# A change to a kernel

A Trainium2 kernel in raw Bass. Each change is traced through the code before it is run; then its result is given, and at the end why.

## The inputs

From the reference program:

~~~python
D_MODEL = 1024
BATCH = 1
SEQ = 256
DEPTH = 2
MEM_TOKENS = 256
GRID_W = 64
A_HEADS = 4
A_HEAD_DIM = D_MODEL // 8
A_WIDTH = A_HEADS * A_HEAD_DIM
A_CONV = 5
A_CHUNK = 128
B_HEADS = 8
B_HEAD_DIM = D_MODEL // 16
B_WIDTH = B_HEADS * B_HEAD_DIM
NA_ROWS = 8
NA_COLS = 16
C_HEADS = 8
C_HEAD_DIM = D_MODEL // 16
C_WIDTH = C_HEADS * 2 * C_HEAD_DIM
Q_BLOCK = 128
X_HEADS = 4
X_HEAD_DIM = D_MODEL // X_HEADS
FFN_HIDDEN = -(-8 * D_MODEL // (3 * 256)) * 256
ROPE_THETA = 10000.0
LN_EPS = 1e-5
DEEPNORM_ALPHA = (2 * DEPTH) ** 0.25
DEEPNORM_BETA = (8 * DEPTH) ** -0.25
N_EVEN = (DEPTH + 1) // 2
N_ODD = DEPTH // 2
EVEN_IN = 4 * A_WIDTH + 4 * A_HEADS + 3 * B_WIDTH
STATE_NEG = -1e30
CTX_LEN = 256
HEAD_DIM = 64
GROUP_W = D_MODEL // 4
N_HEADS = GROUP_W // HEAD_DIM
N_KV_HEADS = N_HEADS // 2
GQ = N_HEADS // N_KV_HEADS
KV_W = N_KV_HEADS * HEAD_DIM
IN_W = 5 * GROUP_W + 2 * (GROUP_W + 2 * KV_W)
SHORT_CONV = 3
CONF_CONV = 31
WINDOW = 128
N_EXPERTS = 16
EPS = 1e-6
def setup_inputs(seed=0):
    out = dict(first_inputs(seed))
    for name, value in second_inputs(seed + 1).items():
        if name != "x":
            out[name + "_2"] = value
    return out
def setup_inputs(seed=0):
    import zlib
    import numpy as np
    out = dict(_drawn_inputs(seed))
    spreads = {}
    factors = {'even_rpb': 8.0,
     'odd_lambda': 7.376,
     'odd_subln_g': 7.491,
     'ada_b_2': 3.68,
     'norm1_g_2': 8.0,
     'norm2_g_2': 45.183,
     'conv_b_b_2': 64.0,
     'conv_ln_g_2': 200.0,
     'conv_ln_b_2': 200.0,
     'sink_2': 8.0,
     'q_norm_g_2': 189.024,
     'k_norm_g_2': 64.0,
     'final_g_2': 200.0,
     'conv_b_w_2': 3.478}
    for name, (base, spread) in spreads.items():
        noise = np.random.default_rng([zlib.crc32(name.encode()), seed]).standard_normal(out[name].shape)
        drawn = base * np.exp(spread * noise) if base else spread * noise
        out[name] = __import__('jax').numpy.asarray(drawn.astype(out[name].dtype))
    for name, factor in factors.items():
        out[name] = (out[name] * factor).astype(out[name].dtype)
    return out
~~~

## The kernel

This version passes the check below. Parts that the changes do not touch are left out, as marked.

~~~python
import math
from contextlib import ExitStack
import numpy as np
import concourse.bass as bass
from concourse import mybir
F32 = mybir.dt.float32
F32R = mybir.dt.float32r
ALU = mybir.AluOpType
ACT = mybir.ActivationFunctionType
AX = mybir.AxisListType
P = 128
D = 1024
KC = D // P
SEQ = 256
T2 = SEQ // P
DEPTH = 2
A_HEADS, A_CONV = 4, 5
B_HEADS = 8
GRID_W, NA_ROWS, NA_COLS = 64, 8, 16
# ... lines 20 to 22 left out
FFN = 2816
FC = FFN // P
ALPHA = (2 * DEPTH) ** 0.25
# ... lines 26 to 36 left out
UK, UN = 4, 512
RING = 12
# ... lines 39 to 48 left out
for _name, _n in (("ident", 128), ("rot32", 128), ("rot16", 128), ("blk64", 128), ("ones", 128), ("cos1", 256),
                  ("sin1", 256), ("cos2", 256), ("sin2", 256), ("mlmask", 1024), ("winmask", 512),
                  ("namask", 64), ("iota", 32), ("sel4", 512)):
    CONSTS[_name] = (_at, _n)
# ... lines 53 to 59 stand in the diff
          "aff", "top", "out_dma", "ab_in", "logit_max", "router_in", "u_in2", "uvar", "ssq2", "short", "ssq_act", "cleared")
def weight_plan(w):
    units = []
    def block(key, mat, n0, n1, kc=KC):
# ... lines 64 to 66 left out
    def matrix(key, mat, kc=KC):
# ... lines 68 to 79 left out
    for layer in range(DEPTH):
# ... lines 81 to 95 left out
    for layer in range(DEPTH):
# ... lines 97 to 109 left out
    def mark(self, kind, key, n=1):
        self.count[kind] = self.count.get(kind, 0) + n
        assert (kind, key) not in self.seen, (kind, key)
# ... lines 113 to 115 left out
def build(nc, w, out, table, stop=None):
# ... lines 117 to 121 left out
    unit_at, n = {}, 0
    for key, _ in units:
        unit_at[key] = n
        n += 1 if key[0] != "experts" else len(moe_units(key[1])) * (NE // experts_per_group(key[1]))
    with ExitStack() as ctx:
# ... lines 127 to 134 left out
        ring, ring_r = both("ring", [P, RING, UK, UN])
# ... lines 136 to 141 left out
        xT, xT_r = both("xT", [P, KC, 2 * SEQ])
        arena, arena_r = both("arena", [P, 15488])
        stats = sb("stats", [P, 4, 2, 6])
        mv = sb("mv", [P, 4, 2])
        std = sb("std", [P, 4])
        rstd = sb("rstd", [P, 4])
# ... lines 148 to 151 left out
        bank = [ctx.enter_context(nc.psum_tensor(f"bank{i}", [P, 512], F32)) for i in range(8)]
        def aff_of(seqs):
            return aff[:, :, 0:seqs, 0:NE].rearrange("p t s e -> p s t e")
        def con(name):
            at, n = CONSTS[name]
            return const[:, at:at + n]
        def col(name, i=0, n=1):
            return cols[:, COLS[name][0] + i:COLS[name][0] + i + n]
        def area(at, *shape, of=arena):
            n = int(np.prod(shape))
            v = of[:, at:at + n]
            if len(shape) == 1:
                return v
            names = "abcd"[:len(shape)]
            return v.rearrange(f"p ({' '.join(names)}) -> p {' '.join(names)}", **dict(zip(names, shape)))
        ident = con("ident")
        decay = [area(1024, 2, 2, 256), area(3072, 2, 2, 256)]
        nab = area(4096, T2, B_HEADS, 256)
        ln_row = area(4096, 2, D)
# ... lines 171 to 183 left out
        qT = area(8192, 8, SEQ)
        kT = area(10240, 8, SEQ)
# ... lines 186 to 192 stand in the diff
        g2, g3 = (x[0:4, t, :].rearrange("p (s k) -> p s k", k=SEQ) for t in (2, 3))
        g_in, g_forget, g_c, g_tmp = g2[:, 0:2], g2[:, 2:4], g3[:, 0:2], g3[:, 2:4]
# ... lines 195 to 235 left out
        S = {k: sem(k) for k in EVENTS}
# ... lines 237 to 239 left out
        bank_full = [sem(f"bank_full{i}") for i in range(8)]
# ... lines 241 to 244 left out
        dve_step = sem("dve_step")
        act_step = sem("act_step")
        pool_step = sem("pool_step")
        def signal(kind, key, n=1):
            marks.mark(kind, key, n)
            return S[kind], n
        def after(kind, key):
            return S[kind], marks.value(kind, key)
        def slot_of(u):
            if u < first2:
                return RAW_AT + u % RAW_SLOTS, raw_in[u % RAW_SLOTS], 16 * (u // RAW_SLOTS + 1)
            v = u - first2
            return v % RING, ring_in[v % RING], 16 * (v // RING + 1)
        def wide_of(slot):
            return ring[:, slot].rearrange("p a b -> p (a b)").rearrange("p (c n) -> p c n", c=2)
        def hi_of(u):
            return ring_r[:, HI_AT + place[u] % HI_SLOTS]
        def hid_T(c):
            return (hT_hi[0][:, c] if c < 16 else hT_hi[1][:, c - 16]), hT_lo[:, c]
        fills, filled, halves_read = {}, [0] * 8, [0]
        last_fill, last_reader, last_out = [None], {}, {}
        def full(key):
            b, n = fills[key]
            return bank_full[b], n
        def freed(key):
            return bank_free[fills[key][0]], 1
        def bank_of(key):
            return bank[fills[key][0]]
# ... lines 273 to 317 left out
        def _(pe):
            def open_bank(key, b):
                fills[key] = (b, filled[b] + 1)
                if filled[b]:
                    pe.wait_ge(bank_free[b], filled[b])
                filled[b] += 1
                return bank[b]
            dense = [0]
# ... lines 326 to 331 stand in the diff
                return ring[:, slot]
            def w_block(key, kc=KC):
                halves = [weights(key + (h,)) for h in range(-(-kc // UK))]
                return lambda c: halves[c // UK][:, c % UK]
            def filled_now(key):
                b, n = fills[key]
                last_fill[0] = (bank_full[b], n)
                return bank_full[b], 1
            def read(key, n):
                for h in range(n):
# ... lines 342 to 349 stand in the diff
                pe.matmul(dst, w_lo, v_hi, start=False, stop=False)
                return pe.matmul(dst, w_hi, v_lo, start=False, stop=last)
            def half_through(key, h, mm):
# ... lines 353 to 367 stand in the diff
                            mm.then_inc(*filled_now(key + ("out", j)))
# ... lines 369 to 388 stand in the diff
                    b = dense_bank(key + ("out", t))
                    for c in range(KC):
                        mm = pe.matmul(b[:, :], src(c, t), wb(c), start=(c == 0), stop=(c == KC - 1))
                    mm.then_inc(*filled_now(key + ("out", t)))
                read(key, 2)
            def to_T(key, rows, tiles):
                for t in tiles:
                    for h in range(2):
                        b = dense_bank(key + (t, h))
                        for c in range(4):
                            mm = pe.transpose(b[:, P * c:P * c + P], rows(t)[:, (4 * h + c) * P:(4 * h + c + 1) * P], ident)
                        mm.then_inc(*filled_now(key + (t, h)))
            def x_parts(c):
                return x_hi[:, c], x_lo[:, c]
            def m_parts(c):
                return m_hi[:, c], m_lo[:, c]
            def y_parts(c):
                return x_hi[:, c], y1_lo[:, c]
            def scores(u):
                parts = 1 if u["keys"] == 256 else 2
                for part in range(parts):
# ... lines 410 to 417 left out
                    mm.then_inc(bank_full[fills[("s",) + u["key"] + (part,)][0]], 1)
# ... lines 419 to 476 left out
            mm.then_inc(bank_full[7], 1)
            def mlstm_scores(h):
# ... lines 479 to 482 left out
                mm.then_inc(bank_full[6], 1)
                if h == 0:
                    pe.wait_ge(*after("silu", 7))
# ... lines 486 to 488 left out
                mm.then_inc(bank_full[4 + h % 2], 1)
# ... lines 490 to 502 left out
                turn(u)
                values(u)
# ... lines 505 to 517 stand in the diff
                    b = bank_of(key)
                else:
                    b = open_bank(key, 5 + g) if g else dense_bank(key)
                ws = [weights(key + (h, j)) for j in range(4)]
                for k in range(UK):
# ... lines 523 to 527 left out
                else:
                    mm.then_inc(*filled_now(key))
                for j in range(4):
                    last_reader[unit_at[key + (h, j)]] = last_fill[0] if h else (half_read, halves_read[0])
            def ada_T(l, g):
# ... lines 533 to 536 left out
                mm.then_inc(*filled_now(("modsT", l, g)))
            out_proj(("even_out",))
            for layer in range(DEPTH):
                if layer == 1:
                    pe.wait_ge(*after("xT", (2, T2 - 1, 1)))
# ... lines 542 to 556 stand in the diff
                            h = u["n"]
                            b = open_bank(("s",) + u["key"] + (m,), (4, 2)[h % 2] + m)
                            for t in range(2):
                                mm = pe.matmul(b[:, 256 * t:256 * t + 256], half(qT, h, m)[:, t * P:t * P + P],
                                               half(kT, h, m), start=True, stop=True)
                            mm.then_inc(*filled_now(("s",) + u["key"] + (m,)))
                    def square_sums(u):
                        pe.wait_ge(*after("ssq", u["n"]))
                        b = open_bank(("ss", u["n"]), u["n"] % 2)
                        pe.matmul(b[:, 0:SEQ], con("ones"), raw[:, u["n"] % 2, :], start=True, stop=True)\
                          .then_inc(*filled_now(("ss", u["n"])))
# ... lines 568 to 578 left out
                    pe.wait_ge(*after("y_lo", ("diff", C_HEADS - 1)))
                    out_proj(("odd_out",))
                n0 = 3 * layer
# ... lines 582 to 590 stand in the diff
                    project_T(("mem_q", layer, b), x_parts)
                if layer == 0:
                    pe.wait_ge(*after("sc_silu", 0))
                ada_rows(layer, 0, 0)
                pe.wait_ge(*after("proj", ("mem_q", layer, 1, "out", 1)))
# ... lines 596 to 600 left out
                pe.wait_ge(*after("xT", (n0 + 1, T2 - 1, 1)))
                for b in range(-(-FFN // UN)):
                    width = min(UN, FFN - b * UN)
                    project_T(("gate", layer, b), x_parts, width)
                    project_T(("up", layer, b), x_parts, width)
                    if b < 4:
# ... lines 607 to 615 stand in the diff
                return
            for layer in range(DEPTH):
                seqs = 2 if layer == 0 else 1
                n_tok = SEQ * seqs
                tiles = range(2 * seqs)
                def gate_rows_of(kind):
                    for s in range(seqs):
                        pe.wait_ge(*after("diag", (layer, kind, s)))
                        for h in range(2):
                            b = dense_bank(("gbc", layer, kind, s, h))
                            pe.matmul(b[:, :], con("ones"), diag[:, 4 * h:4 * h + 4, :].rearrange("p a b -> p (a b)"),
                                      start=True, stop=True).then_inc(*filled_now(("gbc", layer, kind, s, h)))
                def hidden_T(kind, ts, use=None):
                    for t in ts:
                        pe.wait_ge(*after("xhat", (layer, kind, t)))
                    for c in range(KC):
# ... lines 632 to 634 left out
                        mm.then_inc(*filled_now(("h", layer, kind, c)))
                        if use and c >= 3:
                            use(c - 3)
                    if use:
                        for c in range(KC - 3, KC):
                            mm = use(c)
                        mm.then_inc(*filled_now(("logits", layer)))
                hidden_T(0, range(4))
                pe.wait_ge(*after("hT", (layer, 0, KC - 2)))
                pe.wait_ge(*after("hT_odd", (layer, 0, KC - 1)))
# ... lines 645 to 751 left out
                def product(i, bi, dst, src):
# ... lines 753 to 807 left out
        def _(sp):
# ... lines 809 to 822 left out
            for key, view in units:
# ... lines 824 to 858 left out
                elif before is not None:
                    sp.wait_ge(*last_reader[before])
                sp.dma_start(ring[:, slot, 0:view.shape[1], 0:view.shape[2]], view).then_inc(loaded, 16)
                u += 1
            for t in range(T2):
                sp.wait_ge(*after("x_ready", (5 if stop else "final", t)))
# ... lines 865 to 867 left out
        def _(pool):
# ... lines 869 to 873 left out
            def norm_rows_in(i):
                if i == 0:
                    pool.wait_ge(*after("oT", ("na", B_HEADS - 1)))
                else:
                    for t in range(T2):
                        pool.wait_ge(*after("x_ready", (i - 1, t)))
                for k, name in enumerate(("ln_g", "ln_b")):
                    pool.dma_start(ln_row[:, k, :], w[name][i // 3, i % 3].partition_broadcast(P))\
                        .then_inc(*signal("ln_row_in", (i, k), 16))
            def place_of(*key):
                return place[unit_at[key]] + HI_SLOTS - 1
            at = {place_of("even_out", 0, 0): 0, place_of("mem_q", 0, 0, 0): 1, place_of("gate", 0, 0, 0): 2,
                  place_of("odd_in", 0, 0): 3, place_of("mem_q", 1, 0, 0): 4, place_of("gate", 1, 0, 0): 5}
            for i, u in enumerate(split_units):
# ... lines 888 to 894 stand in the diff
                                       w["rpb_windows"][:, :, ROWS - 1 - r:2 * ROWS - 1 - r, :]).then_inc(*signal("nab_in", r, 16))
                if i in at:
# ... lines 897 to 902 left out
            for t in range(T2):
                pool.wait_ge(*after("x_ready", (4, t)))
            pool.dma_start(x[:, 2:4, :], w["ctx_2"][0].rearrange("(t p) d -> p t d", p=P)).then_inc(*signal("ctx_in", 0, 16))
            steps = [0]
            def link(ins):
                steps[0] += 1
                ins.then_inc(pool_step, 1)
                pool.wait_ge(pool_step, steps[0])
# ... lines 911 to 917 left out
            for layer in range(DEPTH):
# ... lines 919 to 921 left out
                if layer == 1:
                    pool.wait_ge(*after("x2", (0, 1, 3)))
# ... lines 924 to 944 left out
        def _(act):
            steps = [0]
            def link(ins):
                steps[0] += 1
                ins.then_inc(act_step, 1)
                act.wait_ge(act_step, steps[0])
            split, hold = [0], [len(split_units)]
            def split_through(n):
                while split[0] < min(n + 1, hold[0]):
                    i = split[0]
                    u = split_units[i]
                    kc, n_col = units[u][1].shape[1:]
# ... lines 957 to 962 left out
            def follow(block_key, last=True):
                h = 0
                while block_key + (h,) in unit_at:
                    more = block_key + (h + 1,) in unit_at
                    if more or last:
                        split_through(place[unit_at[block_key + (h,)]] + HI_SLOTS)
                    h += 1
            def evac(key, dst, func=ACT.Copy):
# ... lines 971 to 975 left out
                src = bank_of(key)[:, 0:int(np.prod(dst.shape[1:]))]
                if len(dst.shape) == 3:
                    src = src.rearrange("p (a b) -> p a b", a=dst.shape[1])
# ... lines 979 to 982 left out
            def done(kind, key):
                act.sem_inc(*signal(kind, key))
            def to_T(key, event, dst, t):
                for h in range(2):
                    act.wait_ge(*full(key + (h,)))
                    act.activation(dst[:, 4 * h:4 * h + 4, t * P:t * P + P], bank_of(key + (h,))[:, :].rearrange("p (a b) -> p a b", a=4),
                                   ACT.Copy).then_inc(*signal("xT_hi", event + (h,)))
# ... lines 990 to 1004 left out
            def exps(u, scale_in=True):
                parts = 1 if u["keys"] == 256 else 2
# ... lines 1007 to 1010 left out
                for t in range(2):
                    if u["bias"] is None:
                        key = ("s",) + u["key"] + (0 if parts == 1 else t,)
                        act.wait_ge(*full(key))
                        src = bank_of(key)[:, 0:512] if parts == 2 else bank_of(key)[:, 256 * t:256 * t + 256]
                        scale = u["scale"]
                    else:
                        src, scale = pr[:, t, :], 1.0
# ... lines 1019 to 1070 left out
            for c in range(8):
                act.wait_ge(*after("conv", c))
                act.activation(qkT[:, c, :], qkT[:, c, :], ACT.Silu).then_inc(*signal("silu", c))
# ... lines 1074 to 1097 left out
            for layer in range(DEPTH):
                if layer == 1:
                    act.wait_ge(*after("lam_sums", 0))
                    link(act.activation(lam[:, 2:4], lam[:, 0:2], ACT.Exp))
# ... lines 1102 to 1119 stand in the diff
                            evac(("odd_in", b, "out", t), v_rows[:, t, 512 * (b - 4):512 * (b - 4) + 512])
                            done("proj", ("odd_in", b, "out", t))
                    def diff_exps(u):
                        act.wait_ge(*after("nmax", u["key"]))
                        for m in range(2):
# ... lines 1125 to 1129 left out
                            act.sem_inc(*freed(key))
                        done("probs_exp", u["key"])
                    def diff_out(u):
# ... lines 1133 to 1138 left out
                        act.sem_inc(*freed(key))
# ... lines 1140 to 1148 left out
                    act.activation(dvar, dvar, ACT.Sqrt).then_inc(*signal("rstd", "diff"))
# ... lines 1150 to 1181 left out
                for k in range(FC // 2):
# ... lines 1183 to 1189 left out
                    act.sem_inc(*freed(key))
                    done("silu", (layer, k))
                    if key == last_out[key[:-2]]:
                        follow(("gate", layer, b))
                        follow(("up", layer, b))
                        for i in range(2 * b, k + 1):
# ... lines 1196 to 1202 stand in the diff
                                act.wait_ge(*full(("modsT", layer, 0)))
                            elif layer:
                                act.wait_ge(*full(("modsT", 0, 1)))
# ... lines 1206 to 1211 left out
            def squares_of(layer, kind, ts):
                mine = scalar_tiles(layer, kind, ts)
                if (layer, kind) == (0, 0):
                    act.wait_ge(*after("ctx_in", 0))
                    act.wait_ge(*after("var", (5, T2 - 1)))
                for t in mine:
                    if (layer, kind, t) == (0, 0, 0):
                        act.wait_ge(*after("x_ready", (5, 0)))
                    if kind == 1:
                        act.wait_ge(*after("x2", (layer, 0, t)))
                    elif layer:
                        act.wait_ge(*after("x2", (0 if layer == 1 else DEPTH - 1, 1, t)))
                    ins = act.activation(xhat[:, t, :], x[:, t, :], ACT.Square, accum_out=mv[:, t, 0:1])
                ins.then_inc(*signal("ssq_act", (layer, kind)))
            for layer in range(DEPTH):
# ... lines 1227 to 1301 left out
                act.activation(std[:, 0:len(tiles)], mv[:, 0:len(tiles), 1], ACT.Sqrt).then_inc(*signal("rstd", ("u", layer)))
# ... lines 1303 to 1317 left out
                with act.Fori(0, NE // G) as i:
                    for nb in range(2):
                        act.wait_ge(m["quarters"], 12 * i + 4)
                        act.activation(moe_silu[:, nb, :], bank[nb][:, :], ACT.Silu).then_inc(m["silu"], 1)
                    act.wait_ge(m["g_full"], i + 1)
                    n = P * len(tiles)
                    act.activation(moe_g[:, 0:n], bank[4][:, 0:n], ACT.Copy).then_inc(m["g_sb"], 1)
                    for nb in range(2):
                        act.wait_ge(m["ht_full"], 2 * i + nb + 1)
                        act.activation(moe_hT[:, 4 * nb:4 * nb + 4, :].rearrange("p a b -> p (a b)"), bank[4 + nb][:, :], ACT.Copy)\
                           .then_inc(m["ht_sb"], 1)
                    for nb in range(2):
                        act.wait_ge(m["quarters"], 12 * i + 12)
                        act.activation(moe_y[:, 512 * nb:512 * nb + 512], bank[4 + nb][:, :], ACT.Copy).then_inc(m["y_sb"], 1)
            squares_of("final", 0, range(T2))
            act.wait_ge(*after("ssq2", ("final", 0)))
            act.activation(std[:, 0:2], mv[:, 0:2, 1], ACT.Sqrt).then_inc(*signal("rstd", "final"))
        @block.vector
        def _(dve):
            steps = [0]
            def link(ins):
                steps[0] += 1
                ins.then_inc(dve_step, 1)
                dve.wait_ge(dve_step, steps[0])
            def done(kind, key):
                dve.sem_inc(*signal(kind, key))
            def drop(key):
                dve.sem_inc(*freed(key))
            def ada_T(l, g):
                key = ("modsT", l, g)
                dve.wait_ge(*full(key))
                src = bank_of(key)[:, :].rearrange("p (q j r) -> p j q r", q=4, j=4)[:, :, :, 0:2]
                at = COLS["ada_b"][0] + 48 * l + 16 * g
                bias = cols[:, at:at + 16].rearrange("p (j q) -> p j q", j=4).unsqueeze(3).to_broadcast([P, 4, 4, 2])
# ... lines 1352 to 1376 stand in the diff
                    src = bank_of(key + (h,))[:, :].rearrange("p (a b) -> p a b", a=4)
                    at = (slice(None), slice(4 * h, 4 * h + 4), slice(t * P, t * P + P))
                    link(dve.tensor_tensor(lo[at], src, hi[at], ALU.subtract))
                    drop(key + (h,))
# ... lines 1381 to 1384 left out
            def maxima(u):
                parts = 1 if u["keys"] == 256 else 2
# ... lines 1387 to 1389 left out
                for part in range(parts):
# ... lines 1391 to 1393 left out
                    src = bank_of(key)[:, :].rearrange("p (t k) -> p t k", k=u["keys"])
                    if u["bias"] is not None:
# ... lines 1396 to 1400 left out
                        src = pr[:, ts, :]
# ... lines 1402 to 1419 left out
            def output(u, gate=None):
                key = ("o",) + u["key"]
                dve.wait_ge(*full(key))
                for i, (y, p0) in enumerate(u["y"]):
                    src = bank_of(key)[p0:p0 + y.shape[0], 256 * i:256 * i + 256]
                    if gate is not None:
                        link(dve.tensor_tensor(y, src, gate, ALU.mult))
                        src = y
                    if u["parts"] is not None:
                        hi, lo = u["parts"][i]
# ... lines 1430 to 1446 left out
            def gates():
                dve.wait_ge(*after("gate_b_in", 0))
                dve.wait_ge(*after("xT", ("mem", T2 - 1, 1)))
                for kind, dst in ((0, g_in), (1, g_forget)):
                    dve.wait_ge(*full(("gates", kind)))
                    src = bank_of(("gates", kind))[0:4, :].rearrange("p (d k) -> p d k", d=2)
# ... lines 1453 to 1456 left out
                dve.scalar_tensor_tensor(g_tmp, g_forget, -1.0, g_forget, ALU.mult, ALU.max).then_inc(*signal("gate_abs", 0))
                dve.wait_ge(*after("gate_exp", 0))
                dve.tensor_scalar(g_tmp, g_tmp, 1.0, None, ALU.add).then_inc(*signal("gate_ln1", 0))
# ... lines 1460 to 1486 left out
                link(dve.tensor_scalar(qkT[:, c, :], qk_pad[:, c, 0:SEQ], col("conv", c), None, ALU.mult))
                for j in range(1, A_CONV):
                    ins = dve.scalar_tensor_tensor(qkT[:, c, :], qk_pad[:, c, j:j + SEQ], col("conv", 8 * j + c), qkT[:, c, :],
                                                   ALU.mult, ALU.add)
# ... lines 1491 to 1534 left out
            dve.wait_ge(*after("proj", "a_o"))
# ... lines 1536 to 1551 left out
            for layer in range(DEPTH):
                n0 = 3 * layer
                if layer == 1:
# ... lines 1555 to 1559 left out
                    link(ins)
                    done("lam_sums", 0)
                    dve.wait_ge(*after("lam_exps", 0))
# ... lines 1563 to 1576 stand in the diff
                            key = ("s",) + u["key"] + (k,)
                            dve.wait_ge(*full(key))
                            link(dve.tensor_reduce(small[:, m, 12 + 2 * k:14 + 2 * k],
                                                   bank_of(key)[:, :].rearrange("p (t k) -> p t k", t=2), AX.X, ALU.max))
# ... lines 1581 to 1607 left out
                    dve.wait_ge(*after("rstd", "diff"))
# ... lines 1609 to 1612 left out
                    for h in range(C_HEADS):
                        dve.wait_ge(*after("y_hi", ("diff", h)))
                        dve.tensor_tensor(y1_lo[:, h], y1T[:, h, :], x_hi[:, h], ALU.subtract).then_inc(*signal("y_lo", ("diff", h)))
# ... lines 1616 to 1618 left out
                residual_norm(n0 + 1, ("mem_o", layer))
                norm_T(n0 + 1)
                for k in range(FC // 2):
# ... lines 1622 to 1636 stand in the diff
                residual_norm(n0 + 2, ("down", layer))
                if layer == 0:
                    norm_T(n0 + 2)
# ... lines 1640 to 1652 left out
            def norm_rows(layer, kind, ts):
# ... lines 1654 to 1661 left out
                dve.wait_ge(*after("rstd", ("n2", layer, kind) if layer != "final" else "final"))
# ... lines 1663 to 1671 left out
            for layer in range(DEPTH):
# ... lines 1673 to 1750 left out
                for nb in range(2):
                    for t in tiles:
# ... lines 1753 to 1756 left out
                        xs = x[:, t, 512 * nb:512 * nb + 512]
# ... lines 1758 to 1813 left out
                def rows_in(i):
                    for h in range(2):
                        dve.wait_ge(m["xg_full"], 2 * i + h + 1)
                        for s in range(seqs):
                            shape = [P, 4, G, CAP]
                            src = bank[6 + h][:, :].rearrange("p (c e s k) -> p c e s k", c=4, e=G, s=seqs)[:, :, :, s, :]
                            tmp, dst = (v[:, 4 * h:4 * h + 4, :].rearrange("p c (e s k) -> p c e s k", e=G, s=seqs)[:, :, :, s, :] for v in (moe_tmp, moe_x))
# ... lines 1821 to 1855 left out
                    dve.tensor_tensor(x[:, t, :], x[:, t, :], a, ALU.add).then_inc(*signal("x2", (layer, 1, t)))
                dve.wait_ge(*after("x2", (layer, 1, tiles[-1])))
# ... lines 1858 to 1863 left out
def consts():
# ... lines 1865 to 1870 left out
    for name, r in (("rot32", 32), ("rot16", 16)):
        m = np.zeros((P, P), np.float32)
        lo = p[(p // r) % 2 == 0]
# ... lines 1874 to 1894 left out
    kc = np.arange(GRID_W)[None]
# ... lines 1896 to 1902 left out
def layout(a):
# ... lines 1904 to 1907 left out
    parts = {
# ... lines 1909 to 1937 left out
~~~

## The check

Each version is built for the chip and then run in the instruction-level simulator with its race detector on. The run must end, and the outputs must be finite and agree with the reference within bounds. A version can fail by a data race, a semaphore race, a deadlock, NaN or inf, wrong values, a read of memory that it has not written, or a refusal by the build. The simulator fills memory that was never written with NaN and refuses most reads of bytes that still belong to an earlier tile. The race detector takes semaphore waits and drains, with what follows from them, as order. Queue order serves between TensorE's matmuls and transposes, except in the row-tile case below; on another engine it does not order a compute instruction's write after an earlier compute instruction's read, whatever the distance. It also counts as data races, when nothing orders them, two engines on one PSUM bank and 32-partition quadrant, reads included; two matmuls from different row tiles of one tiling mode into one bank and quadrant; and two Pool instructions in which different Q7 cores both read or both write the same 16 partitions, the cores being counted from each operand's start partition. A wait on an engine's compute instruction covers its earlier compute instructions. Most reads of SBUF or PSUM bytes last written under another tensor's name are refused, padding included.

## Change 1, to the kernel above

~~~diff
--- before.py
+++ after.py
@@ -53,7 +53,7 @@
     _at += _n
 NCONST = _at
 EVENTS = ("const_in", "ident_in", "cols_in", "gate_b_in", "gate_w_in", "sink_in", "x_in", "mem_in", "ctx_in", "nab_in", "ln_row_in", "final_row_in", "xT", "proj",
-          "var", "rstd", "x_ready", "x2", "conv", "silu", "gate_abs", "gate_exp", "gate_ln1", "gate_ln",
+          "var", "rstd", "x_ready", "x_half", "x2", "conv", "silu", "gate_abs", "gate_exp", "gate_ln1", "gate_ln",
           "gate_rows", "gate_cols", "decay", "decay_exp", "nmax", "probs", "probs_exp",
           "probsT", "oT", "rope_out", "sq", "rms", "hid", "lam_in", "lam_sums", "lam_exps", "zero", "ssq", "sc_silu",
           "mods_rows", "mods", "diag", "gates_bc", "u_in", "uconv", "u_norm", "yb", "xhat", "hT", "hT_odd", "aff_exp", "w_hi", "w_lo", "xT_hi", "y_hi", "y_lo", "h_full", "h_hi", "gate_w_hi",
@@ -186,7 +186,6 @@
         v_rows = area(12288, T2, D)
         raw = area(14336, 2, SEQ)
         rcos = area(14848, 2, SEQ)
-        hT = area(8192, FC, SEQ)
         hT_lo = area(8192, FC, SEQ, of=arena_r)
         hT_hi = [area(0, 16, SEQ, of=arena_r), area(6144, FC - 16, SEQ, of=arena_r)]
         hsilu = area(13824, 2, 512)
@@ -326,6 +325,10 @@
             def dense_bank(key):
                 dense[0] += 1
                 return open_bank(key, dense[0] % 4)
+            side = [0]
+            def side_bank(key):
+                side[0] += 1
+                return open_bank(key, 4 + side[0] % 4)
             def weights(key):
                 slot, loaded, n = slot_of(unit_at[key])
                 pe.wait_ge(loaded, n)
@@ -342,8 +345,9 @@
                     last_reader[unit_at[key + (h,)]] = last_fill[0]
             def split_weights(key, h):
                 u = unit_at[key + (h,)]
-                pe.wait_ge(*after("w_lo", u))
-                return hi_of(u), ring_r[:, slot_of(u)[0]]
+                return u, hi_of(u), ring_r[:, slot_of(u)[0]]
+            def chunk_split(u, c):
+                pe.wait_ge(*after("w_lo", (u, c)))
             def passes(dst, w_parts, x_parts, first, last):
                 (w_hi, w_lo), (v_hi, v_lo) = w_parts, x_parts
                 pe.matmul(dst, w_hi, v_hi, start=first, stop=False)
@@ -353,15 +357,17 @@
                 halves_read[0] += 1
                 last_reader[unit_at[key + (h,)]] = (half_read, halves_read[0])
                 mm.then_inc(half_read, 1)
-            def project_T(key, src, width=512):
-                out_banks = [dense_bank(key + ("out", j)) for j in range(width // 256)]
+            def project_T(key, src, width=512, new_bank=dense_bank):
+                out_banks = [new_bank(key + ("out", j)) for j in range(width // 256)]
                 last_out[key] = key + ("out", len(out_banks) - 1)
                 for h in range(2):
-                    hi, lo = split_weights(key, h)
+                    u, hi, lo = split_weights(key, h)
                     for j, b in enumerate(out_banks):
                         for m in range(2):
                             c0 = (2 * j + m) * P
                             for c in range(UK):
+                                if j == m == 0:
+                                    chunk_split(u, c)
                                 mm = passes(b[:, SEQ * m:SEQ * m + SEQ], (hi[:, c, c0:c0 + P], lo[:, c, c0:c0 + P]), src(UK * h + c),
                                             h == m == c == 0, h == m == 1 and c == UK - 1)
                         if h == 1:
@@ -369,20 +375,34 @@
                     if h == 0:
                         half_through(key, 0, mm)
                 last_reader[unit_at[key + (1,)]] = last_fill[0]
-            def project_rows(key, src, kc=KC):
-                out_banks = [dense_bank(key + ("out", t)) for t in range(T2)]
+            def project_rows(key, src, kc=KC, new_bank=dense_bank, ready=None):
+                out_banks = [new_bank(key + ("out", t)) for t in range(T2)]
                 last_out[key] = key + ("out", T2 - 1)
-                for h in range(-(-kc // UK)):
-                    hi, lo = split_weights(key, h)
-                    for t, b in enumerate(out_banks):
-                        for c in range(UK * h, min(UK * h + UK, kc)):
-                            mm = passes(b[:, :], tuple(v[:, t * P:t * P + P] for v in src(c)), (hi[:, c - UK * h], lo[:, c - UK * h]),
-                                        c == 0, c == kc - 1)
-                        if c == kc - 1:
-                            mm.then_inc(*filled_now(key + ("out", t)))
-                    if c < kc - 1:
-                        half_through(key, h, mm)
-                last_reader[unit_at[key + (h,)]] = last_fill[0]
+                n_units = -(-kc // UK)
+                parts = {}
+                def unit_through(h, t):
+                    if t == 0:
+                        parts[h] = split_weights(key, h)
+                    u, hi, lo = parts[h]
+                    for c in range(UK * h, min(UK * h + UK, kc)):
+                        if t == 0:
+                            if ready:
+                                ready(c)
+                            chunk_split(u, c - UK * h)
+                        mm = passes(out_banks[t][:, :], tuple(v[:, t * P:t * P + P] for v in src(c)), (hi[:, c - UK * h], lo[:, c - UK * h]),
+                                    c == 0, c == kc - 1)
+                    return mm
+                for h in range(n_units - 2):
+                    for t in range(T2):
+                        mm = unit_through(h, t)
+                    half_through(key, h, mm)
+                for t in range(T2):
+                    for h in (n_units - 2, n_units - 1):
+                        mm = unit_through(h, t)
+                        if h == n_units - 2 and t == T2 - 1:
+                            half_through(key, h, mm)
+                    mm.then_inc(*filled_now(key + ("out", t)))
+                last_reader[unit_at[key + (n_units - 1,)]] = last_fill[0]
             def project_rows2(key, src, tiles):
                 wb = w_block(key)
                 for t in tiles:
@@ -505,13 +525,17 @@
             pe.wait_ge(*after("proj", ("even_in", 6, "out", 1)))
             attend(na_units)
             pe.wait_ge(*after("oT", ("na", B_HEADS - 1)))
-            def out_proj(key, kc=KC, src=y_parts):
+            def out_proj(key, kc=KC, src=y_parts, ready=None):
                 for nb in range(2):
-                    project_rows(key + (nb,), src, kc)
+                    project_rows(key + (nb,), src, kc, ready=ready if nb == 0 else None)
             def norm_T(i):
                 for t in range(T2):
-                    pe.wait_ge(*after("x_ready", (i, t)))
-                    to_T(("xT", i), lambda t: x[:, t, :], [t])
+                    for h in range(2):
+                        pe.wait_ge(*after("x_ready" if h else "x_half", (i, t)))
+                        b = side_bank(("xT", i, t, h))
+                        for c in range(4):
+                            mm = pe.transpose(b[:, P * c:P * c + P], x[:, t, (4 * h + c) * P:(4 * h + c + 1) * P], ident)
+                        mm.then_inc(*filled_now(("xT", i, t, h)))
             def ada_rows(l, g, h):
                 key = ("ada", l, g)
                 if h == 1:
@@ -542,15 +566,14 @@
                     for b in range(4):
                         project_T(("odd_in", b), x_parts)
                         for j in range(2):
-                            for m in range(2):
-                                c = 4 * b + 2 * j + m
-                                pe.wait_ge(*after("proj", ("raw", c)))
-                                r = open_bank(("rot", c), 4 + c % 2)
-                                pe.matmul(r[:, 0:SEQ], con("rot32"), raw[:, c % 2, :], start=True, stop=True)\
-                                  .then_inc(bank_full[4 + c % 2], 1)
+                            i = 2 * b + j
+                            pe.wait_ge(*after("proj", ("raw", i)))
+                            r = open_bank(("rot", i), 4 + j)
+                            pe.matmul(r[:, :], con("rot32"), raw.rearrange("p a b -> p (a b)"), start=True, stop=True)\
+                              .then_inc(*filled_now(("rot", i)))
                     for b in (4, 5):
                         project_rows(("odd_in", b), x_parts)
-                    pe.wait_ge(*after("rope_out", 15))
+                    pe.wait_ge(*after("rope_out", 7))
                     pe.wait_ge(*after("proj", ("odd_in", 5, "out", 1)))
                     def diff_scores(u):
                         for m in range(2):
@@ -582,9 +605,9 @@
                 if layer == 0:
                     pe.wait_ge(*after("xT", ("mem", T2 - 1, 1)))
                 for b in range(2):
-                    project_T(("mem_kv", layer, b), m_parts)
+                    project_T(("mem_kv", layer, b), m_parts, new_bank=side_bank)
                 for b in range(2, 4):
-                    project_rows(("mem_kv", layer, b), m_parts)
+                    project_rows(("mem_kv", layer, b), m_parts, new_bank=side_bank)
                 norm_T(n0)
                 pe.wait_ge(*after("xT", (n0, T2 - 1, 1)))
                 for b in range(2):
@@ -607,9 +630,11 @@
                         ada_rows(layer, 1 + b // 2, b % 2)
                     if b in (0, 2):
                         ada_T(layer, b // 2)
-                pe.wait_ge(*after("hid", (layer, FC // 2 - 1)))
                 ada_T(layer, 2)
-                out_proj(("down", layer), FC, hid_T)
+                def hidden_ready(c):
+                    if c % 2 == 0:
+                        pe.wait_ge(*after("hid", (layer, c // 2)))
+                out_proj(("down", layer), FC, hid_T, hidden_ready)
                 if layer == 0:
                     norm_T(n0 + 2)
             if stop:
@@ -888,7 +913,8 @@
                 kc, n = units[u][1].shape[1:]
                 whole, lo = (r[:, slot_of(u)[0], 0:kc, 0:n] for r in (ring, ring_r))
                 pool.wait_ge(*after("w_hi", u))
-                pool.tensor_tensor(lo, whole, hi_of(u)[:, 0:kc, 0:n], ALU.subtract).then_inc(*signal("w_lo", u))
+                for c in range(kc):
+                    pool.tensor_tensor(lo[:, c], whole[:, c], hi_of(u)[:, c, 0:n], ALU.subtract).then_inc(*signal("w_lo", (u, c)))
                 if i == HI_SLOTS:
                     for r in range(ROWS):
                         pool.dma_start(nab[64 * (r % 2):64 * (r % 2) + 64, r // 2, :, :].rearrange("p h (i k) -> p h i k", k=GRID_W),
@@ -1102,18 +1128,15 @@
                     done("lam_exps", 0)
                     for b in range(4):
                         for j in range(2):
-                            for m in range(2):
-                                c = 4 * b + 2 * j + m
-                                if m == 0:
-                                    follow(("odd_in", b), last=False)
-                                    act.wait_ge(*full(("odd_in", b, "out", j)))
-                                if c >= 2:
-                                    act.wait_ge(*after("rope_out", c - 2))
-                                else:
-                                    act.wait_ge(*after("lam_sums", 0))
-                                link(act.activation(raw[:, c % 2, :], bank_of(("odd_in", b, "out", j))[:, 256 * m:256 * m + 256], ACT.Copy))
-                                done("proj", ("raw", c))
-                            act.sem_inc(*freed(("odd_in", b, "out", j)))
+                            i = 2 * b + j
+                            follow(("odd_in", b), last=False)
+                            act.wait_ge(*full(("odd_in", b, "out", j)))
+                            if i:
+                                act.wait_ge(*full(("rot", i - 1)))
+                            else:
+                                act.wait_ge(*after("lam_sums", 0))
+                            link(act.activation(raw.rearrange("p a b -> p (a b)"), bank_of(("odd_in", b, "out", j))[:, :], ACT.Copy))
+                            done("proj", ("raw", i))
                         follow(("odd_in", b))
                     for b in (4, 5):
                         for t in range(T2):
@@ -1196,7 +1219,8 @@
                             act.wait_ge(*after("h_full", (layer, i)))
                             c = 2 * i
                             hi = hT_hi[0][:, c:c + 2] if c < 16 else hT_hi[1][:, c - 16:c - 14]
-                            act.activation(hi, hT[:, c:c + 2, :], ACT.Copy).then_inc(*signal("h_hi", (layer, i)))
+                            product = bank_of(("up", layer, i // 2, "out", i % 2))[:, :].rearrange("p (a b) -> p a b", a=2)
+                            act.activation(hi, product, ACT.Copy).then_inc(*signal("h_hi", (layer, i)))
                         if b in (1, 3):
                             g = 1 + b // 2
                             if g == 2:
@@ -1352,25 +1376,41 @@
                 dst = mods_all[:, l, 16 * g:16 * g + 16, :].rearrange("p (j q) s -> p j q s", j=4)
                 link(dve.tensor_tensor(dst, src, bias, ALU.add))
                 drop(key)
+            def step(ins):
+                steps[0] += 1
+                ins.then_inc(dve_step, 1)
+                return steps[0]
             def residual_norm(i, key):
-                for nb in range(2):
-                    for t in range(T2):
-                        k = key + (nb, "out", t)
-                        dve.wait_ge(*full(k))
-                        xs = x[:, t, 512 * nb:512 * nb + 512]
-                        link(dve.scalar_tensor_tensor(xs, xs, ALPHA, bank_of(k)[:, :], ALU.mult, ALU.add))
-                        drop(k)
-                        link(dve.bn_stats(stats[:, t, nb, :], xs))
+                def add_up(nb, t):
+                    k = key + (nb, "out", t)
+                    dve.wait_ge(*full(k))
+                    xs, b = x[:, t, 512 * nb:512 * nb + 512], bank_of(k)[:, :]
+                    link(dve.scalar_tensor_tensor(b, xs, ALPHA, b, ALU.mult, ALU.add))
+                    link(dve.bn_stats(stats[:, t, nb, :], b))
                 for t in range(T2):
+                    add_up(0, t)
+                for t in range(T2):
+                    add_up(1, t)
                     link(dve.bn_aggr(mv[:, t, :], stats[:, t, :, :].rearrange("p a b -> p (a b)")))
                     dve.tensor_scalar(mv[:, t, 1:2], mv[:, t, 1:2], LN_EPS, None, ALU.add).then_inc(*signal("var", (i, t)))
-                for t in range(T2):
+                    if t == 0:
+                        dve.wait_ge(*after("ln_row_in", (i, 1)))
+                    centred = []
+                    for nb in range(2):
+                        b = bank_of(key + (nb, "out", t))[:, :]
+                        centred.append(step(dve.scalar_tensor_tensor(b, b, mv[:, t, 0:1], ln_row[:, 0, 512 * nb:512 * nb + 512],
+                                                                     ALU.subtract, ALU.mult)))
                     dve.wait_ge(*after("rstd", (i, t)))
                     link(dve.reciprocal(rstd[:, t:t + 1], std[:, t:t + 1]))
-                    link(dve.tensor_scalar(x[:, t, :], x[:, t, :], mv[:, t, 0:1], rstd[:, t:t + 1], ALU.subtract, ALU.mult))
-                    dve.wait_ge(*after("ln_row_in", (i, 1)))
-                    link(dve.tensor_tensor(x[:, t, :], x[:, t, :], ln_row[:, 0, :], ALU.mult))
-                    dve.tensor_tensor(x[:, t, :], x[:, t, :], ln_row[:, 1, :], ALU.add).then_inc(*signal("x_ready", (i, t)))
+                    for nb in range(2):
+                        dve.wait_ge(dve_step, centred[nb])
+                        k = key + (nb, "out", t)
+                        dve.scalar_tensor_tensor(x[:, t, 512 * nb:512 * nb + 512], bank_of(k)[:, :], rstd[:, t:t + 1],
+                                                 ln_row[:, 1, 512 * nb:512 * nb + 512], ALU.mult, ALU.add)\
+                           .then_inc(*signal("x_ready" if nb else "x_half", (i, t)))
+                    dve.wait_ge(*after("x_ready", (i, t)))
+                    for nb in range(2):
+                        drop(key + (nb, "out", t))
             def rest_T(key, event, hi, lo, t):
                 for h in range(2):
                     dve.wait_ge(*after("xT_hi", event + (h,)))
@@ -1563,14 +1603,19 @@
                     link(dve.tensor_tensor(lam[:, 4:5], lam[:, 3:4], lam[:, 2:3], ALU.subtract))
                     link(dve.tensor_scalar(lam[:, 5:6], lam[:, 4:5], -LAM_INIT, None, ALU.add))
                     link(dve.tensor_scalar(lam[:, 6:7], col("subln"), 1.0 - LAM_INIT, None, ALU.mult))
-                    for c in range(16):
-                        dst = (qT if c < 8 else kT)[:, c % 8, :]
-                        dve.wait_ge(*after("proj", ("raw", c)))
-                        dve.tensor_tensor(rcos[:, c % 2, :], raw[:, c % 2, :], con("cos1"), ALU.mult)
-                        dve.wait_ge(*full(("rot", c)))
-                        link(dve.tensor_tensor(dst, bank_of(("rot", c))[:, 0:SEQ], con("sin1"), ALU.mult))
-                        drop(("rot", c))
-                        dve.tensor_tensor(dst, dst, rcos[:, c % 2, :], ALU.add).then_inc(*signal("rope_out", c))
+                    for i in range(8):
+                        dst = (qT if i < 4 else kT)[:, 2 * (i % 4):2 * (i % 4) + 2, :]
+                        own, turned_by = (bank_of(k)[:, :].rearrange("p (a b) -> p a b", a=2) for k in (("odd_in", i // 2, "out", i % 2), ("rot", i)))
+                        cos, sin = (con(k).unsqueeze(1).to_broadcast([P, 2, SEQ]) for k in ("cos1", "sin1"))
+                        dve.wait_ge(*after("proj", ("raw", i)))
+                        straight = step(dve.tensor_tensor(rcos, own, cos, ALU.mult))
+                        dve.wait_ge(*full(("rot", i)))
+                        link(dve.tensor_tensor(turned_by, turned_by, sin, ALU.mult))
+                        drop(("odd_in", i // 2, "out", i % 2))
+                        dve.wait_ge(dve_step, straight)
+                        link(dve.tensor_tensor(dst, turned_by, rcos, ALU.add))
+                        drop(("rot", i))
+                        done("rope_out", i)
                     def diff_maxima(u):
                         m = u["n"] % 2
                         for k in range(2):
@@ -1622,15 +1667,17 @@
                     key = ("up", layer, k // 2, "out", k % 2)
                     dve.wait_ge(*after("silu", (layer, k)))
                     dve.wait_ge(*full(key))
-                    link(dve.tensor_tensor(hT[:, 2 * k:2 * k + 2, :].rearrange("p a b -> p (a b)"), bank_of(key)[:, :], hsilu[:, k % 2, :], ALU.mult))
-                    drop(key)
+                    link(dve.tensor_tensor(bank_of(key)[:, :], bank_of(key)[:, :], hsilu[:, k % 2, :], ALU.mult))
                     done("h_full", (layer, k))
                     if key == last_out[key[:-2]]:
                         for i in range(k // 2 * 2, k + 1):
                             dve.wait_ge(*after("h_hi", (layer, i)))
                             hi = hT_hi[0][:, 2 * i:2 * i + 2] if i < 8 else hT_hi[1][:, 2 * i - 16:2 * i - 14]
-                            dve.tensor_tensor(hT_lo[:, 2 * i:2 * i + 2], hT[:, 2 * i:2 * i + 2, :], hi, ALU.subtract)\
-                               .then_inc(*signal("hid", (layer, i)))
+                            mine = ("up", layer, i // 2, "out", i % 2)
+                            link(dve.tensor_tensor(hT_lo[:, 2 * i:2 * i + 2], bank_of(mine)[:, :].rearrange("p (a b) -> p a b", a=2), hi,
+                                                   ALU.subtract))
+                            drop(mine)
+                            done("hid", (layer, i))
                         if k // 2 in (0, 2):
                             ada_T(layer, k // 4)
                 ada_T(layer, 2)
~~~

### Trace

1. Hunks in order.
 - EVENTS gains `x_half`. The `hT` view is dropped, leaving `hT_lo` and `hT_hi`.
 - `side_bank` rotates over banks 4 to 7. `split_weights` no longer waits; `chunk_split` waits on `("w_lo", (u, c))`.
 - `project_T` gains `new_bank` and chunk waits. `project_rows` is reordered so its last two units run per tile.
 - `out_proj` gains `ready`. `norm_T` uses side banks and `x_half`.
 - Rope on PE: eight 512-wide `rot` matmuls into banks 4 and 5, with a final wait on `rope_out` 7.
 - `mem_kv` moves to side banks. The down projection waits per pair of chunks on `hid`.
 - Pool splits per chunk. ACT copies whole banks to `raw`, and makes `h_hi` from PSUM.
 - DVE: `residual_norm` works in PSUM, rope takes pairs, and the gated product stays in the `up` bank.

2. Chunked split. Pool issues `for c in range(kc)` with `lo[:, c] = whole[:, c] - hi[:, c]`, one increment each. A full unit gives 4; the last down unit gives 2 (22 = 5*4 + 2). Could PE wait on a chunk that is never signalled? In `project_rows`, h=5 gives c=20 and 21, so `c - UK*h` is 0 and 1, which matches. In `project_T`, all K is 1024, so c is 0..3. With `j == m == 0` every chunk is waited for before any later j or m uses it. The release of the unit (`half_through` or the last fill) follows all four waits, so reloading the slot is ordered after Pool's writes as well as PE's reads. Pool instructions of one unit touch different bytes and start on the same partition, so no cross-core case arises. This closes.

3. `project_rows` with kc=8: `n_units` is 2 and the first loop is empty. t=0 runs h=0 and h=1, then fills out 0. t=1 runs h=0, marks `half_through(key, 0)`, runs h=1, and fills out 1. `last_reader` of unit 1 is the fill of out 1, the last matmul. With kc=22: h=0..3 run for both tiles, then t=0 takes h=4 and 5, then t=1 takes h=4 (half mark) and 5. `start` falls at c==0 only, in a separate bank per tile, so neither group clears the other's bits.
 Can holding two units starve the split? `follow` of the preceding block reaches `place + HI_SLOTS`, so two units are covered if HI_SLOTS is at least 2. Its value is in left-out lines. ACT's split of unit p+HI_SLOTS needs the release of unit p, which PE reaches without it. No cycle is visible.

4. Dense rotation. `mem_kv` used 4 blocks of 2 banks (8) and `norm_T` used 4 per call. Both are multiples of 4, so later `dense_bank` phases do not move. Side banks go through `open_bank`, which waits `bank_free[b]` at `filled[b]`, so sharing with the fixed users of 4 to 7 is counted. `ada_rows` g=1 and g=2 hold banks 6 and 7 only through the gate and up loop, which opens no side bank. Eight `mem_kv` fills over four banks stall PE until ACT evacuates. This closes as far as printed.

5. `residual_norm`. The four outputs of `out_proj` occupy four distinct dense banks, all held until `drop`; PE meanwhile uses banks 4 to 7. First trip: `b = ALPHA*x + b` has x in SBUF and b in PSUM, one PSUM tensor input, and a 4-byte write. It is linked, then `bn_stats` is linked. Next come aggregate, `var`, `centred` = (b - mean)*gain, then b*rstd + shift into x. Algebraically this is the old normalisation.
 - Is the same-engine write after read ordered? `x` is read in a linked add and written later. `b` is read by linked `bn_stats` before `centred` overwrites it. `centred[nb]` is waited on before its reader. `rstd` and `mv` of the previous norm were read before its waited `x_ready`. All close.
 - Does ACT stall? DVE waits `rstd (i,0)` before producing `var (i,1)`, where it formerly produced both first. An ACT that waited for both variances before the first root would deadlock. That ACT code is left out; the events are keyed per tile, which fits a per-tile root but does not prove it.
 - `ln_row_in (i,1)` counts both 16-increments. Pool reloads `ln_row` only after both `x_ready` of the previous norm, which follow every reader.

6. `norm_T`. h=0 reads x columns 0..511 after `x_half`, whose instruction wrote exactly those; h=1 reads 512..1023 after `x_ready`. DVE may still be writing the other half: different bytes. Keys `("xT", i, t, h)` match the consumers' `key + (h,)`. The final `wait x_ready` covers the earlier half too before both banks are dropped.

7. Rope. i = 2b + j; `rot` i goes to bank 4 + j. ACT writes all of `raw` for i after `full(("rot", i-1))`, so PE's previous read is complete; DVE no longer reads `raw`. i=0 waits `lam_sums`, which covers the `hsilu` bytes that `raw` overlaps.
 - Do ACT and DVE meet on the `odd_in` bank? ACT's copy is linked before `("raw", i)`, and DVE waits for that before `own`. They are ordered.
 - Each DVE operation has one PSUM input: own*cos, turned*sin, turned + `rcos`. `drop` of `odd_in` follows a link issued after `straight`; a wait on the later instruction covers it. `rcos` is rewritten only after the linked add.
 - i=3 writes `qT[:, 6:8]` and i=7 `kT[:, 6:8]`, the old c=6,7 and 14,15. ACT's `freed` was removed and DVE's `drop` replaces it: one release per fill.
 - The 512-column fp32 output is one 2 KiB bank, which the Trainium skill's PSUM page permits.

8. FFN. DVE multiplies in place in the `up` bank (PSUM and SBUF inputs), links, and signals `h_full`. ACT copies it to `hi` after `h_full`; DVE waits `h_hi`, subtracts into `hT_lo`, links, drops, and signals `hid`. First trip: k=0 and 1 are both multiplied, then both taken. While ACT reads the bank of i=1, DVE may read that of i=0, a different bank. Last trip: b=5 has width 256, only k=10; `range(10, 11)` and `out 0` are right.
 Cycle? `up` b+1 can need banks that DVE drops ahead of `hid` of b, and that drop needs ACT's `h_hi` of b. ACT does that after gate and up of b and before gate b+1. `follow` before it waits for readers that PE reaches without ACT's `h_hi` of b. No cycle.

9. Down. `hidden_ready(c)` at even c waits `hid (layer, c//2)` before pair c, c+1; t=0 visits all 22 chunks before tile 1 reaches them in either order, and nb=1 comes later. `hid` covers `hi` through DVE's own wait. `ada_T(layer, 2)` now precedes the `hid` waits on PE, and DVE drops its bank after the loop and before `residual_norm`. Should it be a dense bank, the wait of nb=1 on it still ends, since DVE reaches that drop without the down outputs.

10. `hT` as an arena view had no remaining printed reader; `hT_lo` is written under `arena_r` and read under it. `x_half` has a semaphore through EVENTS.

11. No printed line shows a fault. The riskiest new access is the PSUM-resident residual normalised tile by tile; `dve.wait_ge(dve_step, centred[nb])` and the wait on `x_ready` before `drop` close it. What remains open is ACT's hidden order of variance waits. The forecast is a pass.

Verdict before the run: it passes the check (chance of passing: 82 in 100).

### Result

The version passed the check. It also gave the right result on a Trainium2 chip.

## Why change 1 passed

A near version failed with a data race:

~~~text
PsumBankConflict: PSUM bank conflict (core 0): Activation READ(bank3) and the earlier DVE READ(bank3) both use PSUM bank 3, partitions 0-31, and nothing orders them: the earlier instruction is DVE instruction #342 and engine Activation is only synchronized with DVE instructions through #338.
Prior Instruction I-15095 : DVE TensorTensor wait:S[proj]>=12 out=[dt.float32@arena_set+14848:[[15488, 128], [1, 256]]] in=[dt.float32@bank3_set:[[512, 128], [1, 256]], dt.float32@const_set+640:[[3808, 128], [1, 256]]] op=AluOpType.mult  update:S[dve_step]++1
[cut]
~~~

From that version to this one (the hunks that bear on the fault; one other is left out):

~~~diff
--- before.py
+++ after.py
@@ -1130,15 +1129,13 @@
                     for b in range(4):
                         for j in range(2):
-                            for m in range(2):
-                                c = 4 * b + 2 * j + m
-                                if m == 0:
-                                    follow(("odd_in", b), last=False)
-                                    act.wait_ge(*full(("odd_in", b, "out", j)))
-                                if c >= 2:
-                                    act.wait_ge(*after("rope_out", c - 2))
-                                else:
-                                    act.wait_ge(*after("lam_sums", 0))
-                                link(act.activation(raw[:, c % 2, :], bank_of(("odd_in", b, "out", j))[:, 256 * m:256 * m + 256], ACT.Copy))
-                                done("proj", ("raw", c))
+                            i = 2 * b + j
+                            follow(("odd_in", b), last=False)
+                            act.wait_ge(*full(("odd_in", b, "out", j)))
+                            if i:
+                                act.wait_ge(*full(("rot", i - 1)))
+                            else:
+                                act.wait_ge(*after("lam_sums", 0))
+                            link(act.activation(raw.rearrange("p a b -> p (a b)"), bank_of(("odd_in", b, "out", j))[:, :], ACT.Copy))
+                            done("proj", ("raw", i))
                         follow(("odd_in", b))
                     for b in (4, 5):
@@ -1607,18 +1604,17 @@
                     link(dve.tensor_scalar(lam[:, 5:6], lam[:, 4:5], -LAM_INIT, None, ALU.add))
                     link(dve.tensor_scalar(lam[:, 6:7], col("subln"), 1.0 - LAM_INIT, None, ALU.mult))
-                    for c in range(16):
-                        dst = (qT if c < 8 else kT)[:, c % 8, :]
-                        dve.wait_ge(*after("proj", ("raw", c)))
-                        own = ("odd_in", c // 4, "out", c // 2 % 2)
-                        turned_by = bank_of(("rot", c))[:, 0:SEQ]
-                        straight = step(dve.tensor_tensor(rcos[:, c % 2, :], bank_of(own)[:, 256 * (c % 2):256 * (c % 2) + 256], con("cos1"), ALU.mult))
-                        dve.wait_ge(*full(("rot", c)))
-                        link(dve.tensor_tensor(turned_by, turned_by, con("sin1"), ALU.mult))
-                        if c % 2:
-                            drop(own)
+                    for i in range(8):
+                        dst = (qT if i < 4 else kT)[:, 2 * (i % 4):2 * (i % 4) + 2, :]
+                        own, turned_by = (bank_of(k)[:, :].rearrange("p (a b) -> p a b", a=2) for k in (("odd_in", i // 2, "out", i % 2), ("rot", i)))
+                        cos, sin = (con(k).unsqueeze(1).to_broadcast([P, 2, SEQ]) for k in ("cos1", "sin1"))
+                        dve.wait_ge(*after("proj", ("raw", i)))
+                        straight = step(dve.tensor_tensor(rcos, own, cos, ALU.mult))
+                        dve.wait_ge(*full(("rot", i)))
+                        link(dve.tensor_tensor(turned_by, turned_by, sin, ALU.mult))
+                        drop(("odd_in", i // 2, "out", i % 2))
                         dve.wait_ge(dve_step, straight)
-                        link(dve.tensor_tensor(dst, turned_by, rcos[:, c % 2, :], ALU.add))
-                        drop(("rot", c))
-                        done("rope_out", c)
+                        link(dve.tensor_tensor(dst, turned_by, rcos, ALU.add))
+                        drop(("rot", i))
+                        done("rope_out", i)
                     def diff_maxima(u):
                         m = u["n"] % 2
~~~

The easiest place to break was the rope in layer 1. DVE now reads the `odd_in` bank that ACT also copies to `raw`.

In the near version ACT copied that bank in two halves and signalled `("raw", c)` after each. DVE's `own` multiply by `cos1` could start after the first half, while ACT's second copy from the same bank waited only for `lam_sums` (first pair) or `rope_out` c - 2. Neither covers that read.

The message shows this: the DVE multiply reads columns 0 to 255 of `bank3` with the constants at 640, which is `cos1`. ACT's read of `bank3` is likely the second half's copy. ACT was synchronized only through #338 and the multiply is #342; the first pair, with its `lam_sums` wait, fits.

Here one linked `act.activation(raw.rearrange("p a b -> p (a b)"), ...)` takes the whole bank before `done("proj", ("raw", i))`. DVE waits for that event, ACT has no later read of that fill, and DVE's `drop` frees the bank.

The deciding rule is in the message and the check: two engines on one PSUM bank and quadrant need an order, reads included. The Trainium skill's PSUM page reports a hardware error for ScalarE and VectorE reads that overlap. The near version on a chip: not run.

The trace in hindsight. The forecast was right. Step 7 decided it: "ACT's copy is linked before `("raw", i)`, and DVE waits for that before `own`" is the order that the near version lacked. Step 11 ranked the residual norm as riskier, but step 7 had already closed the rope.

Steps 3, 5 and 8 leaned on left-out lines: the size of HI_SLOTS and ACT's order of splits, ACT's roots per tile, and the waits inside `follow`. The pass settles in the simulator that none of them deadlocks, and the chip run gave the right result.

To carry over. When a change makes a second engine read a PSUM bank, list every read of that fill by the first engine and check that the event the second waits for follows the last of them, or that each later one waits for the second's read; a signal after a partial copy orders only that part.
